# A change to a kernel

A Trainium2 kernel in raw Bass. Each change is traced through the code before it is run; then its result is given, and at the end why.

## The inputs

From the reference program:

~~~python
D_MODEL = 1024
BATCH = 1
SEQ = 256
DEPTH = 2
DEC_BATCH = 8
DEC_SEQ = 8
PAST_LEN = 2048
PAGE_SIZE = 128
BRANCH_W = D_MODEL // 2
H_A = 4
DH_A = BRANCH_W // H_A
H_B = 4
DH_B = BRANCH_W // H_B
H_C = 4
DH_C = BRANCH_W // H_C
W_D = BRANCH_W
CONV_W = 3
N_BRANCH = 4
D_FF = 4 * D_MODEL
CHUNK = 64
ROPE_BASE = 10000.0
LN_EPS = 1e-5
NEG_BIG = -1e30
GATE_CLAMP = 1.0 - 1e-6
ALPHA = (2 * DEPTH) ** 0.25
BETA = (8 * DEPTH) ** -0.25
SPLIT_SIZES = (BRANCH_W,) * 4 + (H_A, H_A) + (BRANCH_W,) * 4 + (BRANCH_W,) * 4 + (BRANCH_W,) * 3
P_IN = 15 * BRANCH_W + 2 * H_A
kernel_name = 'hybrid_mlstm_ret_hgrn2_conv_step'
_drawn_inputs = setup_inputs
def setup_inputs(seed: int = 0) -> dict:
    key = jax.random.key(seed)
    ks = jax.random.split(key, 32)
    f32 = jnp.float32
    nrm = lambda k, s: jax.random.normal(k, s, f32)
    return {
        'x_prompt': nrm(ks[0], (BATCH, SEQ, D_MODEL)),
        'x_sample': nrm(ks[1], (DEC_BATCH, DEC_SEQ, D_MODEL)),
        'state_mlstm_C': 0.5 * nrm(ks[2], (DEPTH, DEC_BATCH, H_A, DH_A, DH_A)),
        'state_mlstm_n': 0.5 * nrm(ks[3], (DEPTH, DEC_BATCH, H_A, DH_A)),
        'state_mlstm_m': 2.0 + nrm(ks[4], (DEPTH, DEC_BATCH, H_A)),
        'state_ret': nrm(ks[5], (DEPTH, DEC_BATCH, H_B, DH_B, DH_B)),
        'state_hgrn': 0.5 * nrm(ks[6], (DEPTH, DEC_BATCH, H_C, DH_C, DH_C)),
        'state_conv': nrm(ks[7], (DEPTH, DEC_BATCH, CONV_W - 1, W_D)),
        'w_in': nrm(ks[8], (DEPTH, D_MODEL, P_IN)) * D_MODEL ** -0.5,
        'b_mlstm_gate': jnp.concatenate([0.1 * nrm(ks[9], (DEPTH, H_A)),
                                         jnp.linspace(3.0, 6.0, H_A, dtype=f32)[None, :] + 0.1 * nrm(ks[10], (DEPTH, H_A))], axis=-1),
        'norm_a': 1.0 + 0.05 * nrm(ks[11], (DEPTH, BRANCH_W)),
        'norm_b': 1.0 + 0.05 * nrm(ks[12], (DEPTH, BRANCH_W)),
        'norm_c': 1.0 + 0.05 * nrm(ks[13], (DEPTH, BRANCH_W)),
        'lb_c': 0.5 * nrm(ks[14], (DEPTH, H_C * DH_C)),
        'conv_w': nrm(ks[15], (DEPTH, CONV_W, W_D)) * CONV_W ** -0.5,
        'w_branch': nrm(ks[16], (DEPTH, N_BRANCH, BRANCH_W, D_MODEL)) * (BRANCH_W ** -0.5 * BETA),
        'w_gate': nrm(ks[17], (DEPTH, D_MODEL, N_BRANCH * D_MODEL)) * D_MODEL ** -0.5,
        'b_gate': 0.1 * nrm(ks[18], (DEPTH, N_BRANCH * D_MODEL)),
        'w_out': nrm(ks[19], (DEPTH, D_MODEL, D_MODEL)) * (D_MODEL ** -0.5 * BETA),
        'ln1_g': 1.0 + 0.05 * nrm(ks[20], (DEPTH, D_MODEL)),
        'ln1_b': 0.02 * nrm(ks[21], (DEPTH, D_MODEL)),
        'ln2_g': 1.0 + 0.05 * nrm(ks[22], (DEPTH, D_MODEL)),
        'ln2_b': 0.02 * nrm(ks[23], (DEPTH, D_MODEL)),
        'w_up': nrm(ks[24], (DEPTH, D_MODEL, D_FF)) * D_MODEL ** -0.5,
        'w_down': nrm(ks[25], (DEPTH, D_FF, D_MODEL)) * (D_FF ** -0.5 * BETA),
    }
def setup_inputs(seed=0):
    import zlib
    import numpy as np
    out = dict(_drawn_inputs(seed))
    spreads = {}
    factors = {'norm_a': 8.0, 'norm_b': 8.0, 'norm_c': 8.0, 'b_gate': 7.052}
    for name, (base, spread) in spreads.items():
        noise = np.random.default_rng([zlib.crc32(name.encode()), seed]).standard_normal(out[name].shape)
        drawn = base * np.exp(spread * noise) if base else spread * noise
        out[name] = __import__('jax').numpy.asarray(drawn.astype(out[name].dtype))
    for name, factor in factors.items():
        out[name] = (out[name] * factor).astype(out[name].dtype)
    return out
~~~

## The kernel

This version passes the check below. Parts that the changes do not touch are left out, as marked.

~~~python
from contextlib import ExitStack
import concourse.bass as bass
from concourse import mybir
ALU = mybir.AluOpType
ACT = mybir.ActivationFunctionType
F32 = mybir.dt.float32
F32R = mybir.dt.float32r
BF16 = mybir.dt.bfloat16
U32 = mybir.dt.uint32
P = 128
DEPTH, SEQ, NB, DS = 2, 256, 8, 8
NS = NB * DS
T = SEQ + NS
H = 4
DM = 1024
KD = DM // P
KF = 4 * KD
ALPHA = (2 * DEPTH) ** 0.25
KSCALE = float(P) ** -0.5
EPS = 1e-5
CLAMP = 1.0 - 1e-6
NEG = -1e30
SP4 = 448
TILES = ((0, P), (P, P), (SEQ, NS))
RING = 3
BANKS = 3
LEVELS = (4, 8, 16, 32, 64)
PN, PCW, PBG, PLN, PLB = 0, 12, 24, 56, 88
NPAR = 92
def const_layout():
    at, off = {}, 0
    for name, n in (("ident", P), ("perm", P), ("tri", P), ("trib", P), ("diag", P), ("lv4", P), ("lv8", P),
                    ("lv16", P), ("lv32", P), ("lv64", P), ("dtab", H * 320), ("inter", H * NS),
                    ("toend", H * 2), ("seqmask", NB), ("vmask", H * NB), ("cos", T), ("sin", T),
                    ("scan", T), ("sel", H * P)):
        at[name] = (off, n)
        off += n
    return at, off
CONST_AT, NCONST = const_layout()
def slots_of_layer():
    s = []
    for kind in ("vC", "fC", "qC", "gC", "vA", "qA", "kA", "oA", "ifA", "cD", "xD", "bD"):
        s += [("in", kind, h) for h in range(1 if kind == "ifA" else H)]
    def mixed(n):
        for half in range(2):
            for m in range(4):
                s.append(("gate", n, 4 * half + m))
            for m in range(2):
                s.append(("br", n, 4 * half + 2 * m))
    mixed("C")
    for kind in ("vB", "qB", "kB", "gB"):
# ... lines 52 to 59 left out
SLOTS = slots_of_layer()
NSLOT = len(SLOTS)
IN_COL = {"ifA": 2048, "qA": 0, "kA": 512, "vA": 1024, "oA": 1536, "qB": 2056, "kB": 2568, "vB": 3080, "gB": 3592,
          "qC": 4104, "fC": 4616, "vC": 5128, "gC": 5640, "xD": 6152, "bD": 6664, "cD": 7176}
BRANCH = {"A": 0, "B": 1, "C": 2, "D": 3}
Y_PAIR = {"C": 0, "A": 1, "B": 0, "D": 1}
MIXERS = "CAB"
def tiles_of_layer():
    t = []
    for i, (kind, a, b) in enumerate(SLOTS):
        if kind == "br":
            t += [("br", a, b), ("br", a, b + 1)]
        elif kind != "down" or b == 3:
            t.append((kind, a, b))
        if turns_values(i):
            t.append(("vt", *SLOTS[i - 1][1:]))
    return t
def turns_values(i):
    return i > 0 and SLOTS[i - 1][0] == "in" and SLOTS[i - 1][1][0] == "v"
def sigmoids(tile):
    return tile[0] == "gate" or tile[0] == "in" and tile[1] in ("fC", "qC", "gC", "oA", "gB")
def frees(tile):
    kind, a, _ = tile
    if kind in ("gate", "vt"):
        return "act"
    return "dve" if kind != "in" or a in ("fC", "qC", "gC", "gB", "xD") else "act"
def hi_engine(c):
    return "dve" if c >= RING and sigmoids(SLOTS[(c - RING) % NSLOT]) else "act"
LTILES = tiles_of_layer()
NTILE = len(LTILES)
def freed(engine, n):
    full, rest = divmod(n, NTILE)
    per = sum(frees(t) == engine for t in LTILES)
    return full * per + sum(frees(t) == engine for t in LTILES[:rest])
def rounded(engine, n):
    return sum(hi_engine(c) == engine for c in range(n))
BEFORE = "before"
PHASES = {
# ... lines 98 to 105 left out
    "b_rope": (("pe", ("fin", -1, 1)), ("dve", 0)),
    "b_score": (("pe", ("b_rope", 0, 1)), ("dve", 0)),
    "numC": (("pe", ("fin", -1, 1)), ("act", (0, ("fin", -1, 3))), ("dve", 0)),
    "numA": (("pe", (("a_score", 0, 3), ("fin", -1, 2))), ("act", 0), ("dve", 0), ("dve", 1), ("act", 3)),
    "numB": (("pe", (("b_score", 0, 1), ("fin", -1, 2))), ("act", (0, ("fin", -1, 3))), ("dve", 0)),
    "b_mean": (("pe", ("num", 0, 1)), ("dve", 0), ("act", 1)),
    "finC": (("pe", (("num", 0, 1), ("num", 0, 2))), ("dve", 0), ("act", (0, ("fin", -1, 3))), ("dve", 2)),
    "finA": (("pe", ("num", 0, 4)), ("dve", 0), ("act", (0, ("fin", -1, 3))), ("dve", 2)),
    "finB": (("pe", (("b_mean", 0, 2), ("num", 0, 2))), ("dve", 0), ("act", (0, ("fin", -1, 3))), ("dve", 2)),
    "conv": (("dve", BEFORE),),
    "d_split": (("dve", BEFORE),),
}
COST = {"c_log": 1, "c_first": 1, "c_level": 2, "c_last": 3, "a_gate": 1, "a_cum": 1, "a_row": 2,
        "a_score": 2, "b_rope": 2, "b_score": 1, "numC": 1, "numA": 3, "numB": 1, "b_mean": 1,
        "finC": 2, "finA": 1, "finB": 1}
def phases(stage, n):
    return PHASES[stage if stage in PHASES else stage + n]
def schedule_of_layer():
    index = {s: i for i, s in enumerate(SLOTS)}
    last = lambda kind: index[("in", kind, H - 1)]
    chain = [("c_log", "C", h, last("fC") + 1) for h in range(2)]
# ... lines 127 to 129 left out
        chain += [("num", "C", h, 0), ("fin", "C", h, 0)]
    chain += [("a_gate", "A", 0, index[("in", "ifA", 0)] + 1), ("a_cum", "A", 0, 0), ("a_row", "A", 0, 0)]
    for h in range(H):
        chain += [("a_score", "A", h, 0), ("num", "A", h, 0), ("fin", "A", h, 0)]
    for h in range(H):
        chain += [("b_rope", "B", h, last("gB") + 1), ("b_score", "B", h, 0), ("num", "B", h, 0),
                  ("b_mean", "B", h, 0), ("fin", "B", h, last("gB") + 1)]
    before = {index[("gate", "C", 0)]: "C", index[("br", "A", 0)]: "A", index[("br", "B", 0)]: "B"}
# ... lines 138 to 154 left out
SCHEDULE = schedule_of_layer()
def phase_counts():
    done = {"pe": 0, "act": 0, "dve": 0}
# ... lines 158 to 163 left out
        _, stage, n, h = item
# ... lines 165 to 187 left out
PHASE_TABLE, PHASES_PER_LAYER = phase_counts()
def stages_behind(i):
    found, at = [], None
    for item, rows in zip(SCHEDULE, PHASE_TABLE):
        if item[0] == "slot":
            at = item[1]
        elif at == i:
            found.append((*item[1:], rows))
    return found
def mixer_end(n):
    return max(rows[-1][2] for item, rows in zip(SCHEDULE, PHASE_TABLE)
               if item[0] == "mix" and item[2] == n and item[1] in ("fin", "d_split"))
def tiles_in(i):
    kind, _, b = SLOTS[i]
    return 2 if kind == "br" else int(kind != "down" or b == 3) + turns_values(i)
def slot_of_tile():
    return [i for i in range(NSLOT) for _ in range(tiles_in(i))]
TILE_SLOT = slot_of_tile()
def ends_norm(i):
    return {("out", KD - 1, 0): 0, ("down", KD - 1, 3): 1}.get(SLOTS[i])
def norm_input(i):
    kind, a, b = SLOTS[i]
    if kind == "out":
        return a, 0
    return (a, 1) if kind == "down" and b == 3 else (None, None)
def paired(i):
    return i == 1 or SLOTS[i] == ("up", 1, 0)
HALF = KD // 2
SHIFT_DVE = 3
HEADS_PER_LAYER = 3 * H
def trunk(nc, w, x, cst, par, ifb, st, n0, m0, cb, y_out, sp_out, ss_out, n_out, m_out, c_out):
    with ExitStack() as ctx:
        def sb(name, shape, dt=F32, where=ctx):
            return where.enter_context(nc.sbuf_tensor(name, shape, dt))
        def sem(name):
            return ctx.enter_context(nc.semaphore(name))
        xh = sb("xh", [P, KD, T], F32R)
        xl = sb("xl", [P, KD, T], F32R)
# ... lines 226 to 241 left out
        mix = sb("mix", [P, KD, T])
# ... lines 243 to 250 left out
        hh = sb("hh", [P, T])
        sq = sb("sq", [P, T])
# ... lines 253 to 277 left out
        gps = [ctx.enter_context(nc.psum_tensor(f"gps{i}", [P, 512], F32)) for i in range(BANKS)]
        xp = [ctx.enter_context(nc.psum_tensor(f"xp{i}", [P, 512], F32)) for i in range(5)]
        def c_(name, rows=P):
            off, n = CONST_AT[name]
            return con[0:rows, off:off + n]
# ... lines 283 to 288 left out
        tile_free = {"act": sem("tile_free_act"), "dve": sem("tile_free_dve")}
# ... lines 290 to 296 left out
        ln_half, ln_center, ln_sq, ln_sqsum = sem("ln_half"), sem("ln_center"), sem("ln_sq"), sem("ln_sqsum")
# ... lines 298 to 303 left out
        def q_of(n, h):
            return (za if n == "A" else zc)[:, 0, h, :]
        def k_of(n, h):
            return (za if n == "A" else zc)[:, 1, h, :]
        def v_of(n, h, tile):
            rows = TILES[tile][1]
            return (va if n == "A" else vc)[0:rows, h, tile, :]
        def state_of(n, h):
            return H * MIXERS.index(n) + h if n in MIXERS else None
        def blocks(ap, lo, hi, m):
            return ap[:, :, lo:hi].rearrange("p h (b two m) -> p h b two m", two=2, m=m)
        def per_seq(ap):
            return ap.rearrange("p (b t) -> p b t", t=DS)
        def sample_u(h):
            return ud[:, h, SEQ + 2:SEQ + 2 + NB * (DS + 2)].rearrange("p (b t) -> p b t", t=DS + 2)
        def follow(eng, layer, waits):
            for e, count in waits:
                count = layer * PHASES_PER_LAYER[e] + max(count, 0)
                if count:
                    eng.wait_ge(mix_done[e], count)
        def settled(eng, layer, tile, i):
            n = layer * NTILE + tile - tiles_in(i)
            for e in ("act", "dve"):
                if freed(e, n):
                    eng.wait_ge(tile_free[e], freed(e, n))
        @block.sync
        def _(sp):
            sp.dma_start(raw[:, 0, :, :], w[0, 0]).then_inc(raw_in[0], 16)
            for i in range(KD // 2):
                sp.dma_start(mix[:, 2 * i:2 * i + 2, :], x[:, 2 * i:2 * i + 2, :]).then_inc(x_in[i], 16)
            for c in range(1, RING):
                sp.dma_start(raw[:, c, :, :], w[0, c]).then_inc(raw_in[c], 16)
# ... lines 336 to 369 left out
            for m in range(KD):
                sp.wait_ge(y_ready, m + 1)
                sp.dma_start(y_out[:, m, :], mix[:, m, :]).then_inc(y_sent, 16)
            sp.wait_ge(y_sent, 16 * KD)
            sp.wait_ge(s_out, 32 * DEPTH * HEADS_PER_LAYER)
# ... lines 375 to 381 left out
            def shift(q):
                pool.wait_ge(ln_shift, 2 * q + 1)
                for m in range(SHIFT_DVE, KD):
                    pool.wait_ge(ln_sq, KD * q + m + 1)
                    nc.gpsimd.tensor_tensor(mix[:, m, :], mix[:, m, :], sq[:, :], ALU.subtract).then_inc(ln_shifted, 1)
# ... lines 387 to 394 left out
        def _(act):
            nc.scalar.preload_act_table_set("natural_log_exp_and_others")
            chain = [0]
            def link(ins):
                chain[0] += 1
                ins.then_inc(act_chain, 1)
                act.wait_ge(act_chain, chain[0])
            def split_hi(c):
                if c >= DEPTH * NSLOT or hi_engine(c) != "act":
                    return
                act.wait_ge(raw_in[c % RING], 16 * (c // RING + 1))
                if c >= RING:
                    act.wait_ge(slot_done, c - RING + 1)
                nc.scalar.activation(whi[:, c % RING, :, :], raw[:, c % RING, :, :],
                                     ACT.Copy).then_inc(hi_done["act"], 1)
            def evict(layer, i):
                g = layer * NTILE + i
                kind, a, b = LTILES[i]
                bank = gps[g % BANKS]
                ps = bank[:, 0:T]
                t = tt[:, g % BANKS, :]
                if kind in ("br", "out", "down") or a == "xD":
                    return
                act.wait_ge(slot_done, layer * NSLOT + TILE_SLOT[i] + 1)
                free = tile_free["act"]
                if kind == "vt":
                    v = va if a == "vA" else vc
                    nc.scalar.activation(v[:, b, 0:2, :], bank[:, 0:2 * P].rearrange("p (a c) -> p a c", a=2), ACT.Copy)
                    nc.scalar.activation(v[0:NS, b, 2, :], bank[0:NS, 2 * P:3 * P], ACT.Copy).then_inc(free, 1)
                elif kind == "up":
                    nc.scalar.activation(t, ps, ACT.Relu).then_inc(act_part, 1)
                elif sigmoids(LTILES[i]):
                    if kind == "gate":
                        j = KD * BRANCH[a] + b
                        link(nc.scalar.activation(t, ps, ACT.Abs, bias=prm[:, layer, PBG + j:PBG + j + 1]))
                    else:
                        link(nc.scalar.activation(t, ps, ACT.Abs))
                    link(nc.scalar.activation(t, t, ACT.Exp, scale=-1.0))
                    nc.scalar.activation(t, t, ACT.Ln, bias=1.0).then_inc(act_part, 1)
                elif a[0] == "v":
                    nc.scalar.activation(vf[:, b % 2, :], ps, ACT.Copy).then_inc(free, 1)
                elif a == "ifA":
                    nc.scalar.activation(iff_fm[:, :], bank[0:2 * H, 0:T], ACT.Identity,
                                         bias=bif[:, layer:layer + 1]).then_inc(free, 1)
                elif a in ("qA", "kA", "qB", "kB"):
                    dst = (q_of if a[0] == "q" else k_of)(a[1], b)
                    nc.scalar.activation(dst, ps, ACT.Copy, scale=KSCALE if a[0] == "k" else 1.0).then_inc(free, 1)
                else:
                    nc.scalar.activation(bd[:, b, :], ps, ACT.Copy).then_inc(free, 1)
            def evict_second(layer, i):
                if not sigmoids(LTILES[i]):
                    return
                g = layer * NTILE + i
                kind, a, b = LTILES[i]
                t = tt[:, g % BANKS, :]
                seconds[0] += 1
                act.wait_ge(dve_part, seconds[0])
                if kind == "gate":
                    nc.scalar.activation(gt[:, b % 4, :], t, ACT.Exp).then_inc(tile_free["act"], 1)
                elif a == "oA":
                    nc.scalar.activation(za[:, 2, b, :], t, ACT.Exp).then_inc(tile_free["act"], 1)
                else:
                    nc.scalar.activation(t, t, ACT.Exp, scale=-1.0 if a == "fC" else 1.0).then_inc(act_part, 1)
            def phase(stage, n, h, k, layer, done):
# ... lines 459 to 490 left out
                    else:
                        nc.scalar.activation(sq[:, :], xp[3][:, 0:T], ACT.Square)
                        done(nc.scalar.activation(hh[:, :], xp[3][:, 0:T], ACT.Copy))
                elif stage == "num":
                    done(nc.scalar.activation(sq[:, :], hh[:, :], ACT.Square))
                elif stage == "b_mean":
                    done(nc.scalar.activation(sq[:, :], hh[:, :], ACT.Square))
                elif stage == "fin":
                    link(nc.scalar.activation(rs[:, :], xp[4][:, 0:T], ACT.Ln, scale=1.0 / P, bias=eps[:, 0:1]))
                    done(nc.scalar.activation(rs[:, :], rs[:, :], ACT.Exp, scale=-0.5))
            def squares(layer, which, m):
                for j in {HALF: range(3), HALF + 1: range(3, HALF + 2)}.get(m, range(m, m + 1) if m > HALF else ()):
                    e = KD * (2 * layer + which) + j
                    act.wait_ge(ln_center, e + 1)
                    if j >= BANKS:
                        act.wait_ge(ln_added, (KD - 2) * (2 * layer + which) + max(j - BANKS, 1))
                    nc.scalar.activation(tt[:, j % BANKS, :], mix[:, j, :], ACT.Square).then_inc(ln_sq, 1)
            def layer_norm(layer, which):
                q = 2 * layer + which
                act.wait_ge(ln_mean, q + 1)
                nc.scalar.activation(sq[:, :], xp[1][:, 0:T], ACT.Copy, scale=1.0 / KD).then_inc(ln_shift, 1)
                nc.scalar.activation(hh[:, :], xp[1][:, 0:T], ACT.Square, scale=1.0 / KD).then_inc(ln_shift, 1)
                act.wait_ge(ln_var, q + 1)
                link(nc.scalar.activation(rs[:, :], rs[:, :], ACT.Ln, bias=eps[:, 0:1]))
                nc.scalar.activation(rs[:, :], rs[:, :], ACT.Exp, scale=-0.5).then_inc(ln_rstd, 1)
                for m in range(KD):
                    act.wait_ge(ln_scaled, KD * q + m + 1)
                    bias = prm[:, layer, PLN + 16 * which + 8 + m:PLN + 16 * which + 9 + m]
                    if q == 2 * DEPTH - 1:
                        nc.scalar.activation(mix[:, m, :], mix[:, m, :], ACT.Identity, bias=bias).then_inc(y_ready, 1)
                    else:
                        nc.scalar.activation(xh[:, m, :], mix[:, m, :], ACT.Identity, bias=bias).then_inc(x_hi, 1)
            split_hi(0)
            for k in range(KD):
                act.wait_ge(x_in[k // 2], 16)
                nc.scalar.activation(xh[:, k, :], mix[:, k, :], ACT.Copy).then_inc(x_hi, 1)
            split_hi(1)
            split_hi(2)
            seconds = [0]
            for layer in range(DEPTH):
                tile = 0
                for item, rows in zip(SCHEDULE, PHASE_TABLE):
                    if item[0] == "slot":
                        slot_i = item[1]
                        for i in range(tile - tiles_in(slot_i - 1) if slot_i else 0, tile):
                            evict_second(layer, i)
                        split_hi(layer * NSLOT + slot_i + RING)
                        for _ in range(tiles_in(item[1])):
                            evict(layer, tile)
                            tile += 1
                        if layer == 0 and slot_i == H - 1:
                            act.wait_ge(setup_lb, 1)
                            nc.scalar.activation(oml[:, 1, :], oml[:, 0, :], ACT.Exp).then_inc(setup_act, 1)
                            act.wait_ge(setup_dve, 1)
# ... lines 545 to 558 left out
        def _(dve):
            V = nc.vector
            chain = [0]
            def link(ins):
                chain[0] += 1
                ins.then_inc(dve_chain, 1)
                dve.wait_ge(dve_chain, chain[0])
            for k in range(KD):
                dve.wait_ge(x_hi, k + 1)
                V.tensor_tensor(xl[:, k, :], mix[:, k, :], xh[:, k, :].bitcast(F32), ALU.subtract).then_inc(x_lo, 1)
            dve.wait_ge(ident_in, 16)
            dve.wait_ge(const_in, 48)
            V.tensor_copy(negb[:, :], ee[:, :])
            V.tensor_copy(idb[:, :], ident)
            V.memset(eps[:, :], EPS)
            V.tensor_tensor(oml[:, 0, :], prm[:, 1, PLB:PLB + H], prm[:, 0, PLB:PLB + H], ALU.subtract).then_inc(setup_lb, 1)
            dve.wait_ge(setup_act, 1)
            link(V.tensor_scalar_add(oml[:, 1, :], oml[:, 1, :], 1.0))
# ... lines 577 to 580 left out
            def split_hi(c):
                if c >= DEPTH * NSLOT or hi_engine(c) != "dve":
                    return
                dve.wait_ge(raw_in[c % RING], 16 * (c // RING + 1))
                dve.wait_ge(slot_done, c - RING + 1) if c >= RING else None
                V.tensor_copy(whi[:, c % RING, :, :], raw[:, c % RING, :, :]).then_inc(hi_done["dve"], 1)
            def evict_second(layer, i):
                kind, a, b = LTILES[i]
                if not sigmoids(LTILES[i]) or kind == "gate" or a == "oA":
                    return
                g = layer * NTILE + i
                t = tt[:, g % BANKS, :]
                act_parts[0] += 1
                dve.wait_ge(act_part, act_parts[0])
                if a == "fC":
                    V.tensor_scalar(zc[:, 1, b, :], t, oml[:, layer, b:b + 1], None, ALU.mult).then_inc(tile_free["dve"], 1)
                else:
                    V.tensor_tensor(zc[:, 0 if a == "qC" else 3, b, :], gps[g % BANKS][:, 0:T], t,
                                    ALU.mult).then_inc(tile_free["dve"], 1)
            def evict(layer, i):
                g = layer * NTILE + i
                kind, a, b = LTILES[i]
                if frees(LTILES[i]) != "dve" and not sigmoids(LTILES[i]):
                    return
                ps = gps[g % BANKS][:, 0:T]
                t = tt[:, g % BANKS, :]
                free = tile_free["dve"]
                if kind in ("br", "out", "down") or a == "xD":
                    dve.wait_ge(slot_done, layer * NSLOT + TILE_SLOT[i] + 1)
                else:
                    act_parts[0] += 1
                    dve.wait_ge(act_part, act_parts[0])
                if kind == "up":
                    link(V.tensor_tensor(t, t, t, ALU.mult))
                    link(V.tensor_copy(ah[:, a, :], t))
                    V.tensor_tensor(al[:, a, :], t, ah[:, a, :].bitcast(F32), ALU.subtract).then_inc(free, 1)
                elif kind in ("out", "down"):
                    link(V.scalar_tensor_tensor(out=mix[:, a, :], in0=xh[:, a, :].bitcast(F32), scalar=ALPHA, in1=ps,
                                                op0=ALU.mult, op1=ALU.add))
                    V.scalar_tensor_tensor(out=mix[:, a, :], in0=xl[:, a, :].bitcast(F32), scalar=ALPHA,
                                           in1=mix[:, a, :], op0=ALU.mult, op1=ALU.add).then_inc(free, 1)
                elif kind == "gate":
                    j = KD * BRANCH[a] + b
                    link(V.tensor_scalar(gt[:, b % 4, :], ps, prm[:, layer, PBG + j:PBG + j + 1], 0.0, ALU.add, ALU.min))
                    V.tensor_tensor(t, gt[:, b % 4, :], t, ALU.subtract).then_inc(dve_part, 1)
                elif kind == "br":
                    if a == "C":
                        V.tensor_tensor(mix[:, b, :], ps, gt[:, b % 4, :], ALU.mult).then_inc(free, 1)
                    else:
                        link(V.tensor_tensor(t, ps, gt[:, b % 4, :], ALU.mult))
                        V.tensor_tensor(mix[:, b, :], mix[:, b, :], t, ALU.add).then_inc(free, 1)
                elif a == "xD":
                    V.memset(ud[:, b, 0:2], 0.0)
                    V.tensor_tensor(ud[:, b, 2:2 + SEQ], ps[:, 0:SEQ], bd[:, b, 0:SEQ], ALU.mult)
                    V.tensor_copy(sample_u(b)[:, :, 0:2], cbs[:, layer, b, :, :])
                    V.tensor_tensor(sample_u(b)[:, :, 2:2 + DS], per_seq(ps[:, SEQ:T]), per_seq(bd[:, b, SEQ:T]),
                                    ALU.mult).then_inc(free, 1)
                elif a == "fC":
                    V.scalar_tensor_tensor(out=t, in0=ps, scalar=0.0, in1=t, op0=ALU.max, op1=ALU.add).then_inc(dve_part, 1)
                else:
                    V.scalar_tensor_tensor(out=t, in0=ps, scalar=0.0, in1=t, op0=ALU.min,
                                           op1=ALU.subtract).then_inc(dve_part, 1)
            def split_mix(m):
                V.tensor_copy(ah[:, m, :], mix[:, m, :]).then_inc(mix_split, 1)
                splits[0] += 1
                dve.wait_ge(mix_split, splits[0])
                V.tensor_tensor(al[:, m, :], mix[:, m, :], ah[:, m, :].bitcast(F32), ALU.subtract).then_inc(mix_split, 1)
                splits[0] += 1
            def spans(m):
                return [(0, SEQ)] + ([(SEQ, T)] if m == DS // 2 else [])
            def distances(m, buf):
                for lo, hi in spans(m):
                    b = blocks(zc[:, 2, :, :], lo, hi, m)
                    z = blocks(z12[:, buf, :, :], lo, hi, m)
                    mid = b[:, :, :, 0, m - 1:m].to_broadcast([P, H, (hi - lo) // (2 * m), m])
                    V.tensor_tensor(z[:, :, :, 0, :], mid, b[:, :, :, 0, :], ALU.subtract)
                    last = V.tensor_tensor(z[:, :, :, 1, :], b[:, :, :, 1, :], mid, ALU.subtract)
                return last
            def apply_qk(m, buf):
                for lo, hi in spans(m):
                    z = blocks(z12[:, buf, :, :], lo, hi, m)
                    q = blocks(zc[:, 0, :, :], lo, hi, m)
                    k = blocks(zc[:, 1, :, :], lo, hi, m)
                    V.tensor_tensor(z[:, :, :, 0, :], z[:, :, :, 0, :], k[:, :, :, 0, :], ALU.mult)
                    last = V.tensor_tensor(z[:, :, :, 1, :], z[:, :, :, 1, :], q[:, :, :, 1, :], ALU.mult)
                return last
# ... lines 667 to 669 left out
                def late(ap, width):
                    if not level:
                        return ap
                    return ap.rearrange("p (b two m) -> p b two m", two=2, m=m)[:, :, 1, :]
# ... lines 674 to 687 left out
            def phase(stage, n, h, k, layer, done):
# ... lines 689 to 763 left out
                    V.tensor_tensor(pt[:, h, 0:256], xp[1][:, 0:256], d[:, 0:256], ALU.mult)
                    V.tensor_tensor(pt[:, h, 256:384], xp[1][:, 256:384], d[:, 0:128], ALU.mult)
                    done(V.tensor_tensor(pt[0:NS, h, 384:SP4], xp[1][0:NS, 384:SP4], d[0:NS, 256:320], ALU.mult))
                elif stage == "num" and k == 3:
                    link(V.tensor_tensor(sq[:, :], sq[:, :], xp[2][:, 0:T], ALU.max))
                    link(V.reciprocal(sq[:, :], sq[:, :]))
                    done(V.tensor_tensor(hh[:, :], xp[3][:, 0:T], sq[:, :], ALU.mult))
                elif stage == "num":
                    if n == "A":
                        ends, mask = (ee[:, 255:256], ee[:, 383:384]), ee[0:NS, 384 + DS - 1:SP4:DS]
                    elif n == "B":
# ... lines 775 to 826 left out
            def split_y(n, h, y):
                pair = Y_PAIR[n]
                link(V.tensor_copy(yh[:, pair, h, :], y))
                return V.tensor_tensor(yl[:, pair, h, :], y, yh[:, pair, h, :].bitcast(F32), ALU.subtract)
            def add_block(layer, which, m):
                total = hh if m < HALF else sq
                first = m in (1, HALF + 1)
                ins = V.tensor_tensor(total[:, :], mix[:, m - 1, :] if first else total[:, :], mix[:, m, :], ALU.add)
                if m in (HALF - 1, KD - 2):
                    ins.then_inc(ln_sum, 1)
                else:
                    link(ins)
            def add_squares(layer, which, blocks_):
                q = 2 * layer + which
                for j in blocks_:
                    dve.wait_ge(ln_sq, KD * q + j + 1)
                    if j > 1:
                        dve.wait_ge(ln_added, (KD - 2) * q + j - 1)
                    V.tensor_tensor(rs[:, :], tt[:, 0, :] if j == 1 else rs[:, :], tt[:, j % BANKS, :],
                                    ALU.add).then_inc(ln_added, 1)
            def center(layer, which, m):
                q = 2 * layer + which
                if m == HALF:
                    dve.wait_ge(ln_half, q + 1)
                for j in range(HALF + 1) if m == HALF else (m,):
                    V.scalar_tensor_tensor(out=mix[:, j, :], in0=xp[0][:, 0:T], scalar=-1.0 / HALF, in1=mix[:, j, :],
                                           op0=ALU.mult, op1=ALU.add).then_inc(ln_center, 1)
                if m == HALF + 1:
                    dve.wait_ge(ln_center, KD * q + m + 1)
                    add_block(layer, which, m)
                    add_squares(layer, which, (1, 2))
                elif m == HALF + 2:
                    dve.wait_ge(ln_center, KD * q + m + 1)
                    add_block(layer, which, m)
                    add_squares(layer, which, (3, 4, 5))
                elif m == HALF + 3:
                    add_squares(layer, which, (6,))
            def layer_norm(layer, which):
                q = 2 * layer + which
                dve.wait_ge(ln_shift, 2 * (q + 1))
                dve.wait_ge(ln_sqsum, q + 1)
                V.scalar_tensor_tensor(out=rs[:, :], in0=xp[2][:, 0:T], scalar=1.0 / DM, in1=hh[:, :],
                                       op0=ALU.mult, op1=ALU.subtract).then_inc(ln_var, 1)
                for m in range(SHIFT_DVE):
                    last = V.tensor_tensor(mix[:, m, :], mix[:, m, :], sq[:, :], ALU.subtract)
                link(last)
                dve.wait_ge(ln_rstd, q + 1)
                last = q == 2 * DEPTH - 1
                for m in range(KD):
                    if m >= SHIFT_DVE:
                        dve.wait_ge(ln_shifted, (KD - SHIFT_DVE) * q + m - SHIFT_DVE + 1)
                    gain = prm[:, layer, PLN + 16 * which + m:PLN + 16 * which + m + 1]
                    V.scalar_tensor_tensor(out=mix[:, m, :], in0=mix[:, m, :], scalar=gain, in1=rs[:, :],
                                           op0=ALU.mult, op1=ALU.mult).then_inc(ln_scaled, 1)
                    if m and not last:
                        low_part(layer, which, q, m - 1)
                if not last:
                    low_part(layer, which, q, KD - 1)
            def low_part(layer, which, q, m):
                bias = prm[:, layer, PLN + 16 * which + 8 + m:PLN + 16 * which + 9 + m]
                dve.wait_ge(x_hi, KD * (q + 1) + m + 1)
                V.scalar_tensor_tensor(out=xl[:, m, :], in0=mix[:, m, :], scalar=bias, in1=xh[:, m, :].bitcast(F32),
                                       op0=ALU.add, op1=ALU.subtract).then_inc(x_lo, 1)
            act_parts, splits = [0], [0]
            dve.wait_ge(setup_pool, 1)
            for layer in range(DEPTH):
                tile = 0
                for item, rows in zip(SCHEDULE, PHASE_TABLE):
                    if item[0] == "slot":
                        slot_i = item[1]
                        for i in range(tile - tiles_in(slot_i - 1) if slot_i else 0, tile):
                            evict_second(layer, i)
                        split_hi(layer * NSLOT + slot_i + RING)
                        for _ in range(tiles_in(item[1])):
                            if frees(LTILES[tile]) == "dve":
                                n_free = freed("dve", layer * NTILE + tile - (sigmoids(LTILES[tile - 1]) if tile else 0))
                                if n_free:
                                    dve.wait_ge(tile_free["dve"], n_free)
                                if LTILES[tile][0] == "br":
                                    dve.wait_ge(tile_free["act"], freed("act", layer * NTILE + tile))
                            evict(layer, tile)
                            tile += 1
                            if LTILES[tile - 1][0:2] == ("br", "B"):
                                dve.wait_ge(tile_free["dve"], freed("dve", layer * NTILE + tile))
                                split_mix(LTILES[tile - 1][2])
                        m, which = norm_input(slot_i)
                        if m is not None and m:
                            dve.wait_ge(tile_free["dve"], freed("dve", layer * NTILE + tile))
                            if m < HALF:
                                add_block(layer, which, m)
# ... lines 917 to 929 left out
        def _(pe):
            M = nc.tensor.matmul
            def dense(out, hi, lo, xhi, xlo, start, stop):
                M(out, hi, xhi, start=start, stop=False)
                M(out, hi, xlo, start=False, stop=False)
                return M(out, lo, xhi, start=False, stop=stop)
            def tile_bank(layer, i):
                g = layer * NTILE + i
                if g >= BANKS:
                    e = frees(LTILES[(g - BANKS) % NTILE])
                    pe.wait_ge(tile_free[e], freed(e, g - BANKS + 1))
                return gps[g % BANKS]
            def pair(layer, i, tile):
# ... lines 943 to 955 left out
            def turn_values(layer, i, tile):
                bank = tile_bank(layer, tile + 1)
                if layer == 0 and i == 1:
                    pe.wait_ge(ident_in, 16)
                pe.wait_ge(tile_free["act"], freed("act", layer * NTILE + tile))
                return turn(bank, vf[:, SLOTS[i - 1][2] % 2, :])
            def slot(layer, i, tile):
# ... lines 963 to 981 left out
                for k in range(KD):
                    if kind == "down":
                        f = KD * b + k
                        if a == 0:
                            up = LTILES.index(("up", f, 0))
                            pe.wait_ge(tile_free["dve"], freed("dve", layer * NTILE + up + 1))
                        xhi, xlo = ah[:, f, :], al[:, f, :]
                        first, end = f == 0, f == KF - 1
# ... lines 990 to 1003 left out
            def half_mean(layer, which):
                q = 2 * layer + which
                pe.wait_ge(ln_sum, 2 * q + 1)
                M(xp[0][:, 0:T], ones[:, 1, :], hh[:, :], start=True, stop=True).then_inc(ln_half, 1)
            def layer_norm(layer, which):
                q = 2 * layer + which
                pe.wait_ge(ln_sum, 2 * q + 2)
                M(xp[1][:, 0:T], ones[:, 1, :], sq[:, :], start=True, stop=False)
                pe.wait_ge(ln_center, KD * (q + 1))
                M(xp[1][:, 0:T], ones[:, 1, :], mix[:, KD - 1, :], start=False, stop=True).then_inc(ln_mean, 1)
                pe.wait_ge(ln_added, (KD - 2) * (q + 1))
                M(xp[2][:, 0:T], ones[:, 0, :], rs[:, :], start=True, stop=False)
                pe.wait_ge(ln_sq, KD * (q + 1))
                M(xp[2][:, 0:T], ones[:, 0, :], tt[:, (KD - 1) % BANKS, :], start=False, stop=True).then_inc(ln_sqsum, 1)
            def turn(out_bank, src):
                for i, (lo, n) in enumerate(TILES):
                    last = nc.tensor.transpose(out_bank[0:n, i * P:(i + 1) * P], src[:, lo:lo + n], ident)
                return last
            def scores(bank, n, h):
                q, k = q_of(n, h), k_of(n, h)
                M(bank[:, 0:256], k[:, 0:P], q[:, 0:SEQ], start=True, stop=False, skip_group_check=True)
                M(bank[:, 256:384], k[:, P:SEQ], q[:, P:SEQ], start=False, stop=False, skip_group_check=True)
                return M(bank[0:NS, 384:SP4], k[:, SEQ:T], q[:, SEQ:T], start=False, stop=True, skip_group_check=True)
            def weigh(bank, lhs, h):
                M(bank[:, 0:256], lhs(0), pt[:, h, 0:256], start=True, stop=False, skip_group_check=True)
                M(bank[:, P:SEQ], lhs(1), pt[:, h, 256:384], start=False, stop=False, skip_group_check=True)
                return M(bank[:, SEQ:T], lhs(2), pt[0:NS, h, 384:SP4], start=False, stop=False, skip_group_check=True)
# ... lines 1031 to 1140 left out
    def put(name, value, rows=P):
        off, n = CONST_AT[name]
        c[:rows, off:off + n] = np.asarray(value).reshape(rows, n)
# ... lines 1144 to 1182 left out
def kernel(x_prompt, x_sample, state_mlstm_C, state_mlstm_n, state_mlstm_m, state_ret, state_hgrn, state_conv,
# ... lines 1184 to 1192 left out
    for layer in range(DEPTH):
        for i, (kind, p, q) in enumerate(SLOTS):
# ... lines 1195 to 1225 left out
    for name, v in (("w", w), ("x", x), ("cst", constants()), ("par", par), ("ifb", ifb), ("st", st), ("n0", n0),
# ... lines 1227 to 1229 left out
        args.append(nc.dram_tensor("in_" + name, v.shape, F32, kind="ExternalInput").ap())
    outs = {"y": (P, KD, T), "sp": (DEPTH, HEADS_PER_LAYER, P, P), "ss": (DEPTH, HEADS_PER_LAYER, P, NB, P),
            "n": (DEPTH, P, H, 1 + NB), "m": (DEPTH, H, 1 + NB), "c": (DEPTH, P, H, 1 + NB, 2)}
    for name, shape in outs.items():
        args.append(nc.dram_tensor("out_" + name, shape, F32, kind="ExternalOutput").ap())
# ... lines 1235 to 1248 left out
~~~

## The check

Each version is built for the chip and then run in the instruction-level simulator with its race detector on. The run must end, and the outputs must be finite and agree with the reference within bounds. A version can fail by a data race, a semaphore race, a deadlock, NaN or inf, wrong values, a read of memory that it has not written, or a refusal by the build. The simulator fills memory that was never written with NaN and refuses most reads of bytes that still belong to an earlier tile. The race detector takes semaphore waits and drains, with what follows from them, as order. Queue order serves between TensorE's matmuls and transposes, except in the row-tile case below; on another engine it does not order a compute instruction's write after an earlier compute instruction's read, whatever the distance. It also counts as data races, when nothing orders them, two engines on one PSUM bank and 32-partition quadrant, reads included; two matmuls from different row tiles of one tiling mode into one bank and quadrant; and two Pool instructions in which different Q7 cores both read or both write the same 16 partitions, the cores being counted from each operand's start partition. A wait on an engine's compute instruction covers its earlier compute instructions. Most reads of SBUF or PSUM bytes last written under another tensor's name are refused, padding included.

## Change 1, to the kernel above

~~~diff
--- before.py
+++ after.py
@@ -78,6 +78,8 @@
     return i > 0 and SLOTS[i - 1][0] == "in" and SLOTS[i - 1][1][0] == "v"
 def sigmoids(tile):
     return tile[0] == "gate" or tile[0] == "in" and tile[1] in ("fC", "qC", "gC", "oA", "gB")
+def crossed(i):
+    return i > 0 and all(SLOTS[j][0] == "gate" or SLOTS[j][0] == "in" and sigmoids(SLOTS[j]) for j in (i - 1, i))
 def frees(tile):
     kind, a, _ = tile
     if kind in ("gate", "vt"):
@@ -106,17 +108,18 @@
     "b_rope": (("pe", ("fin", -1, 1)), ("dve", 0)),
     "b_score": (("pe", ("b_rope", 0, 1)), ("dve", 0)),
     "numC": (("pe", ("fin", -1, 1)), ("act", (0, ("fin", -1, 3))), ("dve", 0)),
-    "numA": (("pe", (("a_score", 0, 3), ("fin", -1, 2))), ("act", 0), ("dve", 0), ("dve", 1), ("act", 3)),
+    "numA": (("pe", (("a_score", 0, 3), ("fin", -1, 2))), ("act", 0), ("dve", 1)),
+    "a_sq": (("act", ("num", 0, 2)), ("dve", ("num", 0, 0))),
     "numB": (("pe", (("b_score", 0, 1), ("fin", -1, 2))), ("act", (0, ("fin", -1, 3))), ("dve", 0)),
     "b_mean": (("pe", ("num", 0, 1)), ("dve", 0), ("act", 1)),
     "finC": (("pe", (("num", 0, 1), ("num", 0, 2))), ("dve", 0), ("act", (0, ("fin", -1, 3))), ("dve", 2)),
-    "finA": (("pe", ("num", 0, 4)), ("dve", 0), ("act", (0, ("fin", -1, 3))), ("dve", 2)),
+    "finA": (("pe", (("a_sq", 0, 0), ("a_sq", 0, 1))), ("dve", 0), ("act", (0, ("fin", -1, 3))), ("dve", 2)),
     "finB": (("pe", (("b_mean", 0, 2), ("num", 0, 2))), ("dve", 0), ("act", (0, ("fin", -1, 3))), ("dve", 2)),
     "conv": (("dve", BEFORE),),
     "d_split": (("dve", BEFORE),),
 }
-COST = {"c_log": 1, "c_first": 1, "c_level": 2, "c_last": 3, "a_gate": 1, "a_cum": 1, "a_row": 2,
-        "a_score": 2, "b_rope": 2, "b_score": 1, "numC": 1, "numA": 3, "numB": 1, "b_mean": 1,
+COST = {"c_log": 1, "c_first": 1, "c_level": 2, "c_last": 4, "a_gate": 1, "a_cum": 1, "a_row": 3,
+        "a_score": 2, "b_rope": 2, "b_score": 1, "numC": 1, "numA": 2, "a_sq": 1, "numB": 1, "b_mean": 1,
         "finC": 2, "finA": 1, "finB": 1}
 def phases(stage, n):
     return PHASES[stage if stage in PHASES else stage + n]
@@ -130,7 +133,7 @@
         chain += [("num", "C", h, 0), ("fin", "C", h, 0)]
     chain += [("a_gate", "A", 0, index[("in", "ifA", 0)] + 1), ("a_cum", "A", 0, 0), ("a_row", "A", 0, 0)]
     for h in range(H):
-        chain += [("a_score", "A", h, 0), ("num", "A", h, 0), ("fin", "A", h, 0)]
+        chain += [("a_score", "A", h, 0), ("num", "A", h, 0), ("a_sq", "A", h, 0), ("fin", "A", h, 0)]
     for h in range(H):
         chain += [("b_rope", "B", h, last("gB") + 1), ("b_score", "B", h, 0), ("num", "B", h, 0),
                   ("b_mean", "B", h, 0), ("fin", "B", h, last("gB") + 1)]
@@ -321,6 +324,12 @@
                 count = layer * PHASES_PER_LAYER[e] + max(count, 0)
                 if count:
                     eng.wait_ge(mix_done[e], count)
+        def centered(eng, layer, which, m):
+            if m <= HALF:
+                eng.wait_ge(ln_center, (HALF + 2) * (2 * layer + which) + m + 1)
+            else:
+                t = LTILES.index(("down", m, 3) if which else ("out", m, 0))
+                eng.wait_ge(tile_free["dve"], freed("dve", layer * NTILE + t + 1))
         def settled(eng, layer, tile, i):
             n = layer * NTILE + tile - tiles_in(i)
             for e in ("act", "dve"):
@@ -491,9 +500,7 @@
                     else:
                         nc.scalar.activation(sq[:, :], xp[3][:, 0:T], ACT.Square)
                         done(nc.scalar.activation(hh[:, :], xp[3][:, 0:T], ACT.Copy))
-                elif stage == "num":
-                    done(nc.scalar.activation(sq[:, :], hh[:, :], ACT.Square))
-                elif stage == "b_mean":
+                elif stage in ("a_sq", "b_mean"):
                     done(nc.scalar.activation(sq[:, :], hh[:, :], ACT.Square))
                 elif stage == "fin":
                     link(nc.scalar.activation(rs[:, :], xp[4][:, 0:T], ACT.Ln, scale=1.0 / P, bias=eps[:, 0:1]))
@@ -501,7 +508,7 @@
             def squares(layer, which, m):
                 for j in {HALF: range(3), HALF + 1: range(3, HALF + 2)}.get(m, range(m, m + 1) if m > HALF else ()):
                     e = KD * (2 * layer + which) + j
-                    act.wait_ge(ln_center, e + 1)
+                    centered(act, layer, which, j)
                     if j >= BANKS:
                         act.wait_ge(ln_added, (KD - 2) * (2 * layer + which) + max(j - BANKS, 1))
                     nc.scalar.activation(tt[:, j % BANKS, :], mix[:, j, :], ACT.Square).then_inc(ln_sq, 1)
@@ -532,12 +539,17 @@
                 for item, rows in zip(SCHEDULE, PHASE_TABLE):
                     if item[0] == "slot":
                         slot_i = item[1]
-                        for i in range(tile - tiles_in(slot_i - 1) if slot_i else 0, tile):
-                            evict_second(layer, i)
+                        earlier = range(tile - tiles_in(slot_i - 1) if slot_i else 0, tile)
+                        if not crossed(slot_i):
+                            for i in earlier:
+                                evict_second(layer, i)
                         split_hi(layer * NSLOT + slot_i + RING)
                         for _ in range(tiles_in(item[1])):
                             evict(layer, tile)
                             tile += 1
+                        if crossed(slot_i):
+                            for i in earlier:
+                                evict_second(layer, i)
                         if layer == 0 and slot_i == H - 1:
                             act.wait_ge(setup_lb, 1)
                             nc.scalar.activation(oml[:, 1, :], oml[:, 0, :], ACT.Exp).then_inc(setup_act, 1)
@@ -605,6 +617,13 @@
                 ps = gps[g % BANKS][:, 0:T]
                 t = tt[:, g % BANKS, :]
                 free = tile_free["dve"]
+                if kind in ("out", "down"):
+                    link(V.tensor_tensor(mix[:, a, :], xh[:, a, :].bitcast(F32), xl[:, a, :].bitcast(F32), ALU.add))
+                    if a > HALF:
+                        link(V.scalar_tensor_tensor(out=mix[:, a, :], in0=mix[:, a, :], scalar=ALPHA, in1=hh[:, :],
+                                                    op0=ALU.mult, op1=ALU.subtract))
+                    else:
+                        link(V.tensor_scalar(mix[:, a, :], mix[:, a, :], ALPHA, None, ALU.mult))
                 if kind in ("br", "out", "down") or a == "xD":
                     dve.wait_ge(slot_done, layer * NSLOT + TILE_SLOT[i] + 1)
                 else:
@@ -615,10 +634,7 @@
                     link(V.tensor_copy(ah[:, a, :], t))
                     V.tensor_tensor(al[:, a, :], t, ah[:, a, :].bitcast(F32), ALU.subtract).then_inc(free, 1)
                 elif kind in ("out", "down"):
-                    link(V.scalar_tensor_tensor(out=mix[:, a, :], in0=xh[:, a, :].bitcast(F32), scalar=ALPHA, in1=ps,
-                                                op0=ALU.mult, op1=ALU.add))
-                    V.scalar_tensor_tensor(out=mix[:, a, :], in0=xl[:, a, :].bitcast(F32), scalar=ALPHA,
-                                           in1=mix[:, a, :], op0=ALU.mult, op1=ALU.add).then_inc(free, 1)
+                    V.tensor_tensor(mix[:, a, :], mix[:, a, :], ps, ALU.add).then_inc(free, 1)
                 elif kind == "gate":
                     j = KD * BRANCH[a] + b
                     link(V.tensor_scalar(gt[:, b % 4, :], ps, prm[:, layer, PBG + j:PBG + j + 1], 0.0, ALU.add, ALU.min))
@@ -764,11 +780,11 @@
                     V.tensor_tensor(pt[:, h, 0:256], xp[1][:, 0:256], d[:, 0:256], ALU.mult)
                     V.tensor_tensor(pt[:, h, 256:384], xp[1][:, 256:384], d[:, 0:128], ALU.mult)
                     done(V.tensor_tensor(pt[0:NS, h, 384:SP4], xp[1][0:NS, 384:SP4], d[0:NS, 256:320], ALU.mult))
-                elif stage == "num" and k == 3:
+                elif stage == "num" and n == "A":
                     link(V.tensor_tensor(sq[:, :], sq[:, :], xp[2][:, 0:T], ALU.max))
                     link(V.reciprocal(sq[:, :], sq[:, :]))
                     done(V.tensor_tensor(hh[:, :], xp[3][:, 0:T], sq[:, :], ALU.mult))
-                elif stage == "num":
+                elif stage in ("num", "a_sq"):
                     if n == "A":
                         ends, mask = (ee[:, 255:256], ee[:, 383:384]), ee[0:NS, 384 + DS - 1:SP4:DS]
                     elif n == "B":
@@ -848,18 +864,15 @@
                 q = 2 * layer + which
                 if m == HALF:
                     dve.wait_ge(ln_half, q + 1)
-                for j in range(HALF + 1) if m == HALF else (m,):
-                    V.scalar_tensor_tensor(out=mix[:, j, :], in0=xp[0][:, 0:T], scalar=-1.0 / HALF, in1=mix[:, j, :],
-                                           op0=ALU.mult, op1=ALU.add).then_inc(ln_center, 1)
-                if m == HALF + 1:
-                    dve.wait_ge(ln_center, KD * q + m + 1)
+                    for j in range(HALF + 1):
+                        V.scalar_tensor_tensor(out=mix[:, j, :], in0=xp[0][:, 0:T], scalar=-1.0 / HALF, in1=mix[:, j, :],
+                                               op0=ALU.mult, op1=ALU.add).then_inc(ln_center, 1)
+                    V.tensor_scalar(hh[:, :], xp[0][:, 0:T], 1.0 / HALF, None, ALU.mult).then_inc(ln_center, 1)
+                    dve.wait_ge(ln_center, (HALF + 2) * (q + 1))
+                elif m < KD - 1:
                     add_block(layer, which, m)
-                    add_squares(layer, which, (1, 2))
-                elif m == HALF + 2:
-                    dve.wait_ge(ln_center, KD * q + m + 1)
-                    add_block(layer, which, m)
-                    add_squares(layer, which, (3, 4, 5))
-                elif m == HALF + 3:
+                    add_squares(layer, which, (1, 2) if m == HALF + 1 else (3, 4, 5))
+                else:
                     add_squares(layer, which, (6,))
             def layer_norm(layer, which):
                 q = 2 * layer + which
@@ -894,12 +907,14 @@
                 for item, rows in zip(SCHEDULE, PHASE_TABLE):
                     if item[0] == "slot":
                         slot_i = item[1]
-                        for i in range(tile - tiles_in(slot_i - 1) if slot_i else 0, tile):
-                            evict_second(layer, i)
+                        earlier = range(tile - tiles_in(slot_i - 1) if slot_i else 0, tile)
+                        if not crossed(slot_i):
+                            for i in earlier:
+                                evict_second(layer, i)
                         split_hi(layer * NSLOT + slot_i + RING)
                         for _ in range(tiles_in(item[1])):
                             if frees(LTILES[tile]) == "dve":
-                                n_free = freed("dve", layer * NTILE + tile - (sigmoids(LTILES[tile - 1]) if tile else 0))
+                                n_free = freed("dve", layer * NTILE + tile - (tiles_in(slot_i - 1) if crossed(slot_i) else 0))
                                 if n_free:
                                     dve.wait_ge(tile_free["dve"], n_free)
                                 if LTILES[tile][0] == "br":
@@ -909,6 +924,9 @@
                             if LTILES[tile - 1][0:2] == ("br", "B"):
                                 dve.wait_ge(tile_free["dve"], freed("dve", layer * NTILE + tile))
                                 split_mix(LTILES[tile - 1][2])
+                        if crossed(slot_i):
+                            for i in earlier:
+                                evict_second(layer, i)
                         m, which = norm_input(slot_i)
                         if m is not None and m:
                             dve.wait_ge(tile_free["dve"], freed("dve", layer * NTILE + tile))
@@ -1009,7 +1027,7 @@
                 q = 2 * layer + which
                 pe.wait_ge(ln_sum, 2 * q + 2)
                 M(xp[1][:, 0:T], ones[:, 1, :], sq[:, :], start=True, stop=False)
-                pe.wait_ge(ln_center, KD * (q + 1))
+                centered(pe, layer, which, KD - 1)
                 M(xp[1][:, 0:T], ones[:, 1, :], mix[:, KD - 1, :], start=False, stop=True).then_inc(ln_mean, 1)
                 pe.wait_ge(ln_added, (KD - 2) * (q + 1))
                 M(xp[2][:, 0:T], ones[:, 0, :], rs[:, :], start=True, stop=False)
~~~

### Trace

**Step 1. The hunks.**
- `crossed(i)`: new host predicate over `SLOTS`.
- `PHASES`: `numA` goes from five rows to three. New `a_sq` has an act row and a dve row. `finA` PE waits on both `a_sq` rows. Buffers: `sq`, `hh`, `xp[2]`, `xp[3]`; semaphore `mix_done`.
- `COST` and chain: `a_sq` added, `c_last` 4, `a_row` 3, `numA` 2.
- `centered`: waits on `ln_center` (6 per norm) or `tile_free["dve"]`.
- ACT phase: Square of `hh` moves to `a_sq`.
- `squares`: wait replaced by `centered`.
- ACT and DVE loops: `evict_second` of the previous slot runs after `evict` when crossed; DVE `n_free` changes.
- DVE `evict` for out/down: `mix[a]` is prepared from `xh`, `xl`, `hh` before `slot_done`.
- DVE phase: `n == "A"` and `a_sq` dispatch.
- `center`: now writes `hh`; centering of blocks 5 to 7 is gone.
- PE `layer_norm`: waits through `centered`.

**Step 2. Which slots are crossed?**
Examples are fC1 after fC0, qC0 after fC3, gate after gate, and gB3 followed by a gate if they are adjacent. fC0 follows vC3, so it is not crossed. `turns_values(i)` needs a value slot at i-1, so a crossed slot has one tile. Slot i-1 may have two: fC0 holds tile g (fC0) and g+1 (vt). At fC1, `earlier` is those two; vt returns at once in both `evict_second` bodies.

**Step 3. Do the part counts still match?**
On ACT at a crossed slot, `evict(i)` raises `act_part` after Ln, then `evict_second(i-1)` waits for `dve_part` and may raise `act_part`. On DVE, `evict(i)` takes the next `act_part` and `evict_second(i-1)` the following one. For fC0, fC1 the ACT increments are Ln0, Ln1, Exp0, and the DVE waits are 1 (fC0), 2 (fC1), 3 (second fC0). Equal order. `dve_part` rises 1 for fC0 and 2 for fC1, and ACT waits for 1 then. Gates and oA raise no second `act_part`, and DVE skips exactly those. If gB3 meets a gate, the order is Ln(gate), then Exp(gB3), on both sides.

**Step 4. Can the delayed second deadlock?**
PE tile g needs tile g-3 freed. With single-tile slots, tile g-3's second is issued at slot i-2, after its evict, so slot i can run. With the double slot: fC1 is g+2 and needs g-1, the value tile, freed by ACT in `evict`; fC2 is g+3 and needs fC0, whose second comes at slot fC1. `split_hi` waits for `slot_done` of slot i, which needs nothing later.
The DVE wait is `freed("dve", ... - tiles_in(slot_i - 1))` at a crossed slot: at fC1 it subtracts two tiles, so fC0's pending free is excluded. At an uncrossed slot the preceding seconds are already issued, so the full count is reachable. A br slot is uncrossed, so ACT has issued the last gate's second before DVE waits for `tile_free["act"]`. No cycle here.

**Step 5. Bytes of `tt`, `gt` and banks.**
Tile i and tile i-1 differ by one (or two at fC0) modulo 3, so the late second touches another `tt` slice and bank. Gate b=4 rewrites `gt[:,0]`, read by br b=0 four tiles earlier; PE waited for the tile three back on DVE, and that wait covers the older instruction. Mixer stages behind slot i use `settled` with the tiles before slot i, and both seconds of slot i-1 are issued before those stages.

**Step 6. `numA` and `a_sq`.**
Row 0 PE, row 1 act after 0, row 2 dve after 1. DVE row 2 takes `stage == "num" and n == "A"`: it reads `sq`, `xp[2]`, `xp[3]` and writes `hh`. The ACT Square has `("num", 0, 2)`, which is that row. The DVE state part has `("num", 0, 0)`.
Could `a_sq` ACT and DVE collide? The old table already ran this state part beside an ACT write of `sq`, both waiting only for row 0. ACT Square reads SBUF only, so no bank is shared. A write of `hh` by the state part would also collide in numC and numB, where ACT writes `hh` beside it.
`finA` PE formerly waited for row 4, which covered the state part by order through row 3. Now it names both `a_sq` rows, so neither is lost. `done` and `PHASES_PER_LAYER` come from `phase_counts`, partly left out. The left-out rows could name an old `num` row of A; the printed ones do not.

**Step 7. New costs.**
`schedule_of_layer` is partly left out, so whether a cost of 4 fits its budget cannot be read. All engines that run mixer stages follow the same `SCHEDULE`, so a shifted placement is shared.

**Step 8. The early write of `mix[a]`.**
For out tile 0: is a reader of `mix[0]` pending? `split_mix(0)` ends with a subtract reading `mix[0]`; the next `split_mix` waits on `splits[0]`, which includes it. The last split's subtract reads `mix[7]`, and out tile 7 writes it only after many linked waits. The br accumulation is covered by `n_free`. PE reads `ah` and `al` for the out product, not `mix`.
For down tile 0: ACT reads of `mix` were waited by `x_hi` in `low_part`; DVE reads raised `x_lo`, which PE needs before the up slots, and DVE waited on `act_part` for those. The same path orders the `xl` and `xh` reads. The three-instruction chain is linked: add, scale, then the final add with `ps` after `slot_done`. Operands are F32 in SBUF except `ps`, the only PSUM input.

**Step 9. `hh` as the half mean.**
`center(4)` waits for `ln_half`, so PE has read `hh`. It writes five centers and then `hh = xp[0]/4`, increments 6q+1 to 6q+6, and waits for 6(q+1). Evictions 5, 6, 7 compute `ALPHA*x - hh + ps`, equal to the removed centering. Tile 4 has `a > HALF` false and is centered in `center`, once. The next writer of `hh` is ACT after `ln_mean`; PE reached that only after `centered(pe, ..., 7)`, i.e. tile 7's free, which follows its linked read of `hh`. `add_block` writes `hh` only for m below 4.

**Step 10. `centered` and the removed waits.**
For q=0, j=0 waits 1, j=4 waits 5; for q=3, j=4 waits 23 of 24. Blocks 5 to 7 wait for the exact free count of ("out", m, 0) or ("down", m, 3), both in `LTILES`. The removed DVE waits before `add_block(5)` and `(6)` covered `mix`; the caller's `tile_free["dve"]` wait covers block m, and the 6(q+1) wait covers block 4. The `sq` sum for m=5 is linked before m=6. `ln_added` still gives six per norm, j=1 to 6, and PE takes square 7. Pool's shift waits for `ln_sq`, whose ACT instruction waited for the block.
The `xp[0]` read is now only in `center(4)`, shortening its life. `tt` writes by squares start after the first `ln_center`, behind DVE's last reads of those slices.

**Step 11. Weighing.**
No certain fault appears. The riskiest new access is the early write of `mix[a]`, closed by the `splits[0]` wait and the `n_free` wait; next is `hh`, closed by `centered(pe, layer, which, KD - 1)`. What remains is the unseen scheduler with cost 4 and unseen phase rows. The forecast is a pass.

Verdict before the run: it passes the check (chance of passing: 80 in 100).

### Result

The version passed the check.

## Why change 1 passed

A near version deadlocked:

~~~text
DeadlockException: Deadlock detected!
simulate(): machine quiescent with 64 timeline(s) still parked — deadlock:
  core 0 I-1779: parked on SemWait { wait: SyncWait { sync_type: semaphore, id: 111, ant_name: Some("slot_done"), wait_mode: sem_ge_imm, wait_value: Some(7), wait_reg: None }, receive_overhead_ns: 8 }
  core 0 I-4317: parked on SemWait { wait: SyncWait { sync_type: semaphore, id: 115, ant_name: Some("tile_free_dve"), wait_mode: sem_ge_imm, wait_value: Some(1), wait_reg: None }, receive_overhead_ns: 11 }
[cut]
~~~

From that version to this one:

~~~diff
--- before.py
+++ after.py
@@ -915,5 +915,5 @@
                         for _ in range(tiles_in(item[1])):
                             if frees(LTILES[tile]) == "dve":
-                                n_free = freed("dve", layer * NTILE + tile - (sigmoids(LTILES[tile - 1]) if tile else 0))
+                                n_free = freed("dve", layer * NTILE + tile - (tiles_in(slot_i - 1) if crossed(slot_i) else 0))
                                 if n_free:
                                     dve.wait_ge(tile_free["dve"], n_free)
~~~

The easiest place to break is the DVE free wait at slot `fC1`. From `SLOTS`, `vC0` to `vC3` and `fC0` give tiles 0 to 8: `fC0` is tile 7, tile 8 is the `vt` tile behind it, and `fC1` is tile 9. The slot is crossed, so DVE runs `evict_second` for `fC0` only after `evict` of `fC1`, and that second raises `tile_free["dve"]` for the first time.

The wait must therefore leave out both tiles of the earlier slot. `tiles_in(slot_i - 1)` subtracts 2, giving `freed("dve", 7)`, which is 0, so there is no wait.

The near version subtracted `sigmoids(LTILES[tile - 1])`. Tile 8 is `vt`, so it subtracted 0 and waited for `freed("dve", 9)`, which is 1. DVE then waited for its own later instruction. The message shows `tile_free_dve` with `wait_value: Some(1)`; the two listed lines name no engine, so this is likely DVE's wait or PE's for tile 10, which reuses tile 7's bank. `slot_done` at 7 is likely ACT waiting for `fC2`.

In the kernel before the change the old expression was safe, because `evict_second` stood ahead of the wait. The rule comes from the code: an engine must not wait for an increment it issues later.

The trace in hindsight. The forecast was right. Step 4 decided it: it subtracts two tiles at `fC1`, so that "fC0's pending free is excluded", which is the exact fault of the near version. Step 2 supplied the two-tile slot it needs. Step 11 ranks the early `mix[a]` write as riskiest and does not return to this wait, though step 4 had closed it.



Steps 6 and 7 rest partly on left-out lines: the remaining phase rows, `phase_counts` and the scheduler with cost 4. Step 8 relies on PE waiting for `x_lo` before the up slots, in lines left out of `pair`. The pass settles these doubts for the simulator. A chip run is not run.

To carry over. When an engine's second half of a tile is moved behind the next tile's first half, recount every free wait between them against what that engine has already issued, and take the case where the earlier slot holds two tiles.
